# A change to a kernel

A Trainium2 kernel in raw Bass. Each change is traced through the code before it is run; then its result is given, and at the end why.

## The inputs

From the reference program:

~~~python
D_MODEL = 1024
BATCH = 1
SEQ = 256
DEPTH = 2
DEC_BATCH = 8
DEC_SEQ = 1
PAST_LEN = 2048
PAGE_SIZE = 128
RWKV_HEADS = 8
RWKV_HEAD_DIM = 64
RWKV_WIDTH = RWKV_HEADS * RWKV_HEAD_DIM
DECAY_LORA = 64
ICLR_LORA = 64
GATE_LORA = 128
GN_EPS = 64e-5
MLA_HEADS = 8
QK_NOPE_DIM = 64
QK_ROPE_DIM = 32
V_HEAD_DIM = 64
MLA_WIDTH = MLA_HEADS * V_HEAD_DIM
Q_LORA = 256
KV_LORA = 128
ROPE_THETA = 10000.0
MLA_SCALE = (QK_NOPE_DIM + QK_ROPE_DIM) ** -0.5
Q_BLOCK = 128
RWKV_PROJ = 3 * RWKV_WIDTH + DECAY_LORA + ICLR_LORA + GATE_LORA
MLA_PROJ = Q_LORA + KV_LORA + QK_ROPE_DIM
IN_PROJ = RWKV_PROJ + MLA_PROJ
MIX_WIDTH = RWKV_WIDTH + MLA_WIDTH
N_MEM = 256
MEM_HEADS = 4
MEM_HEAD_DIM = D_MODEL // MEM_HEADS
D_FF = 2816
RMS_EPS = 1e-6
kernel_name = 'hymba_rwkv7_mla_macaron_step'
~~~

The reference program's inputs, by name, type and shape:

~~~text
x_prompt: float32 [1, 256, 1024]
x_sample: float32 [8, 1, 1024]
cache_ckv: float32 [2, 160, 128, 128]
cache_krope: float32 [2, 160, 128, 32]
state_wkv: float32 [2, 8, 8, 64, 64]
state_shift: float32 [2, 8, 1792]
cache_mem_k: float32 [2, 8, 256, 4, 256]
cache_mem_v: float32 [2, 8, 256, 4, 256]
page_table: int32 [8, 16]
mem_prompt: float32 [1, 256, 1024]
norm_ffn1: float32 [2, 1024]
ffn1_w_gate: float32 [2, 1024, 2816]
ffn1_w_up: float32 [2, 1024, 2816]
ffn1_w_down: float32 [2, 2816, 1024]
norm_mix: float32 [2, 1024]
w_in: float32 [2, 1024, 2208]
shift_mu: float32 [2, 1792]
rwkv_w0: float32 [2, 512]
rwkv_w_up: float32 [2, 64, 512]
rwkv_a0: float32 [2, 512]
rwkv_a_up: float32 [2, 64, 512]
rwkv_g_up: float32 [2, 128, 512]
rwkv_k_k: float32 [2, 512]
rwkv_k_a: float32 [2, 512]
rwkv_r_k: float32 [2, 8, 64]
rwkv_gn_w: float32 [2, 512]
rwkv_gn_b: float32 [2, 512]
mla_q_norm: float32 [2, 256]
mla_w_uq: float32 [2, 256, 768]
mla_kv_norm: float32 [2, 128]
mla_w_uk: float32 [2, 128, 8, 64]
mla_w_uv: float32 [2, 128, 8, 64]
w_out: float32 [2, 1024, 1024]
norm_cross: float32 [2, 1024]
norm_mem: float32 [2, 1024]
mem_w_q: float32 [2, 1024, 1024]
mem_w_k: float32 [2, 1024, 1024]
mem_w_v: float32 [2, 1024, 1024]
mem_w_o: float32 [2, 1024, 1024]
norm_ffn2: float32 [2, 1024]
ffn2_w_gate: float32 [2, 1024, 2816]
ffn2_w_up: float32 [2, 1024, 2816]
ffn2_w_down: float32 [2, 2816, 1024]
norm_final: float32 [1024]
~~~

## The kernel

This version passes the check below. Parts that the changes do not touch are left out, as marked.

~~~python
from contextlib import ExitStack
import numpy as np
import concourse.bass as bass
from concourse import mybir
ALU = mybir.AluOpType
ACT = mybir.ActivationFunctionType
AX = mybir.AxisListType
F32 = mybir.dt.float32
I32 = mybir.dt.int32
P = 128
DEPTH, D, SEQ, NS = 2, 1024, 256, 8
NT = SEQ + NS
KD = D // P
FF = 2816
KF = FF // P
H, HD = 8, 64
NJ = H // 2
# ... lines 18 to 20 left out
PAST, PAGE = 2048, 128
JS = PAST // P
# ... lines 23 to 30 left out
DECAY_C = float(np.exp(-0.5))
NEG = -1e30
VEC = {}
for _name, _tiles in (("ffn1", 8), ("mix", 8), ("cross", 8), ("ffn2", 8), ("mem", 8), ("mu", 14), ("w0", 4),
                      ("a0", 4), ("k_k", 4), ("k_a", 4), ("r_k", 4), ("gn_w", 4), ("gn_b", 4), ("q_norm", 2),
# ... lines 36 to 39 left out
for _name, _cols in (("ident", P), ("blk", P), ("rot", P), ("sel", 4 * P), ("cos", NT), ("sin", NT),
                     ("causal", P), ("pick", H), ("mk", 2 * CHUNK), ("mb", 2 * CHUNK), ("lvl", LEVELS * CHUNK), ("neg0", CHUNK), ("eye", CHUNK),
                     ("keep", SEQ)):
    CON[_name] = (sum(t for _, t in CON.values()), _cols)
NC_ = sum(t for _, t in CON.values())
# ... lines 45 to 47 left out
    SW[_name] = (sum(t for _, t in SW.values()), _cols)
NSW = sum(t for _, t in SW.values())
C_IN, C_OUT, C_Q, C_MEMK, C_MEMV, C_O = 0, 9, 13, 17, 21, 25
# ... lines 51 to 57 stand in the diff
class Signal:
    def __init__(self, name, sem, total, where, unit):
        self.name, self.sem, self.unit, self.where = name, sem, unit, where
        self.base, self.per = total
        self.count = {"before": 0, "layer": 0, "after": 0}
    def by(self, instruction, times=1):
        instruction.then_inc(self.sem, self.unit)
        self.count[self.where["phase"]] += times
    def grant(self, engine):
        engine.sem_inc(self.sem, self.unit)
        self.count["before"] += 1
    def at(self, k):
        phase = self.where["phase"]
        if phase == "before":
            return self.sem, self.unit * k
        if phase == "after":
            return self.sem, self.unit * (self.base + DEPTH * self.per + k)
        return self.sem, self.where["layer"] * (self.unit * self.per) + (k + self.base) * self.unit
class Milestone:
    def __init__(self, shared, place):
        self.shared, self.place = shared, place
    def by(self, instruction):
        self.shared.by(instruction)
        self.place = self.shared.count["layer"]
    def at(self, k):
        return self.shared.at(self.place)
MILESTONES = {
    "tensor_milestones": "ckv_turned qs_ready snew_ready stats_turned weights_turned sv_turned so_turned gn_mean bonus_ready gn_var "
                         "gate_up",
    "vector_milestones": "cq_ready ckv_ready kr_ready qs_out s_gaps s_weights s_picked kk_raw logw_ready sv_ready state_ready so_ready so_out "
                         "rkr_ready centred bonus_out memg_ready ms_less_max "
                         "ms_prob_ready",
    "scalar_milestones": "kk_squared decay_ready iclr_ready sv_decay sv_tok_ready s_shares gd_ready gn_squared gate_out ms_exp_ready",
}
MILESTONE_OF = {name: shared for shared, names in MILESTONES.items() for name in names.split()}
class Chain:
    def __init__(self, engine, done):
        self.engine, self.done = engine, done
    def __call__(self, instruction, signal=None):
        signal = signal or self.done
        signal.by(instruction)
        events = 1 if isinstance(signal, Milestone) else signal.count[signal.where["phase"]]
        self.engine.wait_ge(*signal.at(events))
class Region:
    def __init__(self, tensor, start, end):
        self.tensor, self.at, self.end = tensor, start, end
    def take(self, *dims, parts=P):
        n = int(np.prod(dims))
        assert self.at + n <= self.end, (self.at, n, self.end)
        ap = self.tensor[0:parts, self.at:self.at + n]
        self.at += n
        if len(dims) > 1:
            names = "abcd"[:len(dims)]
            ap = ap.rearrange(f"p ({' '.join(names)}) -> p {' '.join(names)}",
                              **{x: d for x, d in zip(names[1:], dims[1:])})
        return ap
def build(nc, t, totals):
# ... lines 115 to 117 left out
    def signal(name):
        if name in MILESTONE_OF:
            if name not in milestones:
                milestones[name] = Milestone(signal(MILESTONE_OF[name]), totals.get(name, 1))
            return milestones[name]
        if name not in signals:
            unit = 16 if "loaded" in name or "spread" in name or name == "stored" else 1
            signals[name] = Signal(name, ctx.enter_context(nc.semaphore(name)), totals.get(name, (0, 0)), where, unit)
        return signals[name]
    def sbuf(name, shape, dtype=F32):
        return ctx.enter_context(nc.sbuf_tensor(name, shape, dtype))
    with ctx:
        ctx.enter_context(nc.allow_non_contiguous_dma("small strided pieces"))
        bank = [ctx.enter_context(nc.psum_tensor(f"bank{i}", [P, 512], F32)) for i in range(8)]
        con = sbuf("con", [P, NC_])
        vectors = sbuf("vectors", [P, DEPTH * NV + KD])
        vec = sbuf("vec", [P, NV])
        ones = sbuf("ones", [P, P])
        xT = sbuf("xT", [P, KD, NT])
        hT = sbuf("hT", [P, KD, NT])
        sq = sbuf("sq", [P, KD, NT])
        rstd = sbuf("rstd", [P, NT])
        next_gain = sbuf("next_gain", [P, KD])
        ring_a = sbuf("ring_a", [P, 2, 2, KD, P])
        ring_b = sbuf("ring_b", [P, 2, KF, P])
        ring_c = sbuf("ring_c", [P, C_SLOTS, 2 * D])
        shift0 = sbuf("shift0", [P, RW, NS])
        small = sbuf("small", [P, NSW])
# ... lines 146 to 149 left out
        vec_dram = nc.dram_tensor("sample_vectors", (6, NS, H * HD), F32, kind="Internal").ap()
        out_dram = nc.dram_tensor("sample_outputs", (NS, H * HD), F32, kind="Internal").ap()
        def c(name, *dims):
            at, n = CON[name]
            ap = con[:, at:at + n]
            return ap if not dims else ap.rearrange("p (a b) -> p a b", a=dims[0])
        def v(name, k=0):
            at, _ = VEC[name]
            return vec[:, at + k:at + k + 1]
# ... lines 159 to 167 left out
        r = Region(arena, 0, ARENA)
# ... lines 169 to 176 left out
        kr_group = r.take(4, SEQ)
# ... lines 178 to 191 left out
        record = [r.take(JS, REC) for _ in range(2)]
        r = Region(arena, prob_at, prob_at + 5 * 512)
# ... lines 194 to 196 left out
        r = Region(arena, MIX, MIX + 2 * (NT + 1) + NT + QT * NT + NT)
        s_prob = r.take(2, 512)
        s_pt = r.take(2, JS, H)
        r = Region(arena, kr_group_at, prob_at)
# ... lines 201 to 209 left out
        r = Region(arena, MIX, ARENA)
        AR = r.take(NJ, 2, SEQ)
        Bt = r.take(NJ, SEQ)
        Kt = r.take(NJ, SEQ)
        dex = r.take(NJ, SEQ)
        dinv = r.take(NJ, SEQ)
        din = r.take(NJ, SEQ)
# ... lines 217 to 230 left out
        r = Region(ring_b[:].rearrange("p u k n -> p (u k n)"), 0, 2 * KF * P)
        logw = r.take(NJ, NT)
        cum = r.take(NJ, SEQ)
        iclr = r.take(NJ, NT)
        kk = r.take(NJ, NT)
        w1 = r.take(NJ, NT)
# ... lines 237 to 251 stand in the diff
        bonus = r.take(NJ, NT)
        e1 = r.take(NJ, NT)
        e2 = r.take(NJ, NT)
        mixT = hT
# ... lines 256 to 262 stand in the diff
            entry = b * JS + j
            page = engine.value_load(page_table[0:1, bass.ds(entry, 1)])
            loaded.by(engine.dma_start(at, t["pages"][layer, page]), times)
        r = Region(arena, 0, ARENA)
# ... lines 267 to 272 left out
        m_prob_t = r.take(MH, 2, SEQ)
# ... lines 274 to 279 left out
        def mem_slot(b):
            home = (ring_b[:].rearrange("p u k n -> p (u k n)") if b < 2 else
                    ring_a[:].rearrange("p u g k n -> p (u g k n)"))
            return home[:, KD * NM * (b % 2):KD * NM * (b % 2 + 1)] if b < 4 else mem_far[:, b - 4, :]
        SCORE_BANKS = (4, 5, 0, 1)
        def mm(out, lhsT, rhs, start=True, stop=True):
            return nc.tensor.matmul(out, lhsT, rhs, start=start, stop=stop)
# ... lines 287 to 289 left out
        def wait_apart(engine, *waits):
            for s, value in waits:
                engine.wait_ge(s, value)
            if engine.engine in kept:
                engine.reg_alu(kept[engine.engine], kept[engine.engine], 16 * 3, ALU.bitwise_and)
# ... lines 295 to 297 left out
        def use_register(engine):
            engine.wait_ge(signal("inputs_loaded").sem, engine.snap(kept[engine.engine]))
        block = ctx.enter_context(nc.Block())
        @block.sync
        def _(sp):
            where["phase"] = "before"
            loaded = signal("inputs_loaded")
            loaded.by(sp.dma_start(vectors[:], t["vectors"]))
            loaded.by(sp.dma_start(xT[:], t["x"]))
            loaded.by(sp.dma_start(page_table[:], t["page_table"]))
            def ffn(f, layer):
                gu, down = t[f"ffn{f + 1}_gu"], t[f"ffn{f + 1}_down"]
                with sp.Fori(0, KF // 2) as i:
                    for u in range(2):
                        sp.wait_ge(*signal(f"gu_used{u}").at(f * (KF // 2) + i))
                        signal(f"gu_loaded{u}").by(
                            sp.dma_start(ring_a[:, u], gu[layer, 2 * i + u]), KF // 2)
                sp.wait_ge(loaded.sem, 16 * 3)
                with sp.Fori(0, KD // 2) as i:
                    for u in range(2):
                        sp.wait_ge(*signal(f"down_used{u}").at(f * (KD // 2) + i))
                        signal(f"down_loaded{u}").by(
                            sp.dma_start(ring_b[:, u], down[layer, 2 * i + u]), KD // 2)
                    if f == 0:
                        for b in range(2):
                            for n in range(4):
                                j = 4 * i + n
                                load_page(sp, signal(f"past_loaded{b}"), layer, b, j,
                                          record[b][:, bass.ds(j, 1), :].rearrange("p a f -> p (a f)"), KD // 2)
            def used(n):
                for first, name in ((C_O, "cross_ready"), (C_MEMV, "v_ready"), (C_MEMK, "kt_ready"),
                                    (C_Q, "mq_ready"), (C_OUT, "mix_ready"), (C_IN, "proj_ready")):
                    if n >= first:
                        return signal(name).at(2 * (n - first) + 2)
            def blocks(layer):
# ... lines 333 to 346 stand in the diff
                        sp.dma_start(ring_c[:, n % C_SLOTS], t["blocks"][layer, n]))
                    if n == C_OUT + 1:
                        for b in range(4):
                            if b == 0:
                                sp.wait_ge(*signal("operands_ready").at(2))
                            if b == 2:
                                sp.wait_ge(*signal("so_ready").at(1))
                                sp.wait_ge(*signal("stored").at(4))
                            signal(f"mem_k_loaded{b}").by(
                                sp.dma_start(mem_slot(b), t["mem_k"][layer, b].rearrange("p a b -> p (a b)")))
            where["phase"] = "layer"
            with sp.Fori(0, DEPTH) as layer:
# ... lines 359 to 363 left out
        def _(pool):
            chain = Chain(pool, signal("pool_step"))
# ... lines 366 to 369 left out
            with pool.Fori(0, DEPTH) as layer:
                where["layer"] = layer
                wait_apart(pool, signal("mix_added").at(0),
                           signal("cross_added").at(0))
                signal("small_loaded").by(pool.dma_start(small[:], t["small"][layer]))
# ... lines 375 to 382 stand in the diff
                stored.by(pool.dma_start(t["o_shift"][layer], shift_out))
                wait_apart(pool, signal("sv_tok_ready").at(1))
                signal("sv_spread").by(
                    pool.dma_start(vec_dram.rearrange("n b f -> (n b) f"), sv_tok[0:6 * NS, :]))
                wait_apart(pool, signal("sv_spread").at(1))
                for n in range(6):
                    src = vec_dram[n].rearrange("b (h k) -> (b h) k", h=H)
                    src = src.rearrange("p (o k) -> p o k", o=1).broadcast_to([NS * H, 2, HD])
# ... lines 391 to 396 stand in the diff
                def mask(ap):
                    return ap.rearrange("p (o n) -> p o n", o=1).broadcast_to([P, H, CHUNK])
# ... lines 399 to 401 left out
                wait_apart(pool, (signal("constants_loaded").sem, 16))
                for T in range(2):
                    wait_apart(pool, signal("mb_out").at(T + 1))
                    keep_level(T, 1)
                    chain(nc.gpsimd.tensor_tensor(XT[T], compact(T), mask(c("lvl", LEVELS)[:, 0, :]), ALU.mult))
                    chain(nc.gpsimd.tensor_tensor(XT[T], XT[T], mask(c("eye")), ALU.add), signal("xt_begun"))
# ... lines 408 to 412 left out
                stored.by(pool.dma_start(t["o_wkv_s"][layer], S.rearrange("p a b -> p (a b)")))
# ... lines 414 to 440 left out
            stored.by(pool.dma_start(t["y"], hT[:]))
            wait_apart(pool, stored.at(1))
        @block.tensor
        def _(pe):
            def sum_squares(into=6, memory=False):
                signal("sumsq_ready").by(mm(bank[into][:, 0:NT], ones[:], mem_squares if memory else squares))
            def keep_warm(times):
                for _ in range(times):
                    mm(bank[7][:, 0:NT], ones[:], con[:, 0:NT])
            def ffn(f):
                def gate_of(u, at, times, first=False):
                    pe.wait_ge(*signal(f"gu_loaded{u}").at(at + 1))
                    pe.wait_ge(*signal(f"gate_scaled{u}").at(at))
                    for k in range(KD):
                        if first:
                            pe.wait_ge(*signal("h_ready").at((24 if f else 0) + k + 1 - KD))
                        last = mm(bank[u][:, 0:NT], ring_a[:, u, 0, k, :], hT[:, k, :], k == 0, k == KD - 1)
                    signal(f"gate_ready{u}").by(last, times)
                def up_of(u, at, times):
                    pe.wait_ge(*signal(f"hidden_ready{u}").at(at))
                    for k in range(KD):
                        last = mm(bank[2 + u][:, 0:NT], ring_a[:, u, 1, k, :], hT[:, k, :], k == 0, k == KD - 1)
                    signal(f"gu_used{u}").by(last, times)
# ... lines 464 to 489 left out
            def block_of(n):
                pe.wait_ge(*signal(f"block_loaded{n % C_SLOTS}").at(n // C_SLOTS + 1))
                return ring_c[:, n % C_SLOTS, :]
            def project(first, tile, n, rhs, ready, width=NT, h=None):
# ... lines 494 to 496 left out
                w = ring_c[:, blk % C_SLOTS, :].rearrange("p (u k n) -> p u k n", u=2, k=KD)
# ... lines 498 to 503 left out
            def gate(n):
# ... lines 505 to 511 left out
                signal("wa_ready").by(mm(bank[6 + n % 2][:, 0:NT], sw("wa_up")[64 * i:64 * i + 64, j * P:j * P + P],
                                         lora[64 * i:64 * i + 64, :]))
            def key_norm(j):
# ... lines 515 to 520 left out
                signal("kk_norm").by(mm(bank[6 + j % 2][:, 0:NT], c("blk"), w2[:, j, :]))
            def mixing():
                pe.wait_ge(signal("constants_loaded").sem, 16)
# ... lines 524 to 566 left out
                for h in range(H):
# ... lines 568 to 571 left out
                    signal("qlat_ready").by(mm(bank[h % 4][:, 0:NT], uk[o0:o0 + NOPE, h // 2, :],
# ... lines 573 to 576 left out
                for g in range(4):
                    last = mm(spread[:, :, g, :], sel[:, g, :], qr[:, :, SEQ:NT])
# ... lines 579 to 588 left out
            def attention():
# ... lines 590 to 619 left out
                def turn_vectors():
                    wait_apart(pe, signal("sv_ready").at(1))
                    for j in range(NJ):
                        last = tp(bank[7][0:6 * NS, j * P:j * P + P], sv[:, j, :, :].rearrange("p n b -> p (n b)"))
                    signal("sv_turned").by(last)
# ... lines 625 to 632 stand in the diff
                        mm(bank[0][32 * g:32 * g + H, 0:512], queries(SEQ + b, qlat),
                           pages(b, g)[:, :, 0:CL], True, False)
                    for q in range(4):
# ... lines 636 to 647 left out
                def values(b):
# ... lines 649 to 655 left out
                    signal("pv_ready").by(last)
                units = len(UNITS)
                pe.wait_ge(*signal("qs_out").at(1))
                pe.wait_ge(*signal("qlat_out").at(H))
                for m in range(NS + LAG):
# ... lines 661 to 666 stand in the diff
                        turn(b)
                    if 0 < m <= units:
                        prompt_turn(m - 1)
                    if b >= 0:
# ... lines 671 to 678 stand in the diff
                        mm(new, kr[:, SEQ:NT], qr_group[:, 0], False, True)
                        signal("snew_ready").by(tp(bank[6][0:NS, 128:128 + CL], ckv[:, SEQ:NT]))
                wait_apart(pe, signal("s_exp_ready").at(NS))
                pe.wait_ge(*signal("pt_out").at(NS))
                tp(bank[2][0:NS, 0:P], s_bias)
                signal("stats_turned").by(tp(bank[2][0:NS, P:2 * P], s_sum))
                keep_warm(4)
                wait_apart(pe, signal("s_weights").at(1))
                signal("weights_turned").by(
                    tp(bank[2][:, 2 * P:2 * P + NS], s_wide.rearrange("p g r h -> p (g r h)"), NS))
                pe.wait_ge(*signal("s_picked").at(1))
                wait_apart(pe, signal("o_rows").at(NS))
                out = bank[0][:, 0:NS * H]
# ... lines 692 to 697 left out
            def rwkv():
                keep_warm(10)
# ... lines 700 to 702 left out
                keep_warm(2)
# ... lines 704 to 727 left out
            def add(out, lhsT, rhs, start=False, stop=False):
# ... lines 729 to 735 left out
            def solve():
                def span(T, cc):
                    return slice(T * P + CHUNK * cc, T * P + CHUNK * cc + CHUNK)
                def pairs(T, b0, src):
                    for j, o, cc in each_tile():
                        out = bank[b0 + o][rows_of(cc), j * P:j * P + P].rearrange("p (a t) -> p a t", a=2)
                        last = mm(out, src[rows_of(o), j, span(T, cc)], AR[rows_of(o), j, :, span(T, cc)])
# ... lines 743 to 748 left out
                def turn(T, kind, b):
                    src = (AR[:, :, 0, :], Bt, Kt, p[:, 8:12, :])[kind]
                    for j in range(NJ):
                        last = tp(bank[b][:, j * P:j * P + P], src[:, j, T * P:T * P + P])
# ... lines 753 to 1020 left out
        def _(act):
            chain = Chain(act, signal("act_step"))
            def run(out, in_, func=ACT.Copy, done=None, **more):
                chain(nc.scalar.activation(out, in_, func, **more), signal(done) if done else None)
            def root(ap):
                k = signal("root_ready").count[where["phase"]] + 1
                act.wait_ge(*signal("inverse_ready").at(k))
                run(ap, ap, ACT.Sqrt, "root_ready")
            def root_of_norm(width=NT):
                run(spare[:, 0:1], spare[:, 0:1], ACT.Sqrt)
                root(rstd[:, 0:width])
# ... lines 1032 to 1038 left out
            def mixing():
                act.wait_ge(*signal("proj_out").at(3))
                run(sq[:, 0:QT, :].rearrange("p a b -> p (a b)"), cq.rearrange("p a b -> p (a b)"),
                    ACT.Square, "mla_sq_ready")
                run(sq[:, QT, :], ckv, ACT.Square, "mla_sq_ready")
                root(mla_r[:, 0, :])
                root(mla_r[:, 1, :])
                act.wait_ge(*signal("shifted").at(1))
                run(lora[0:64, :], p[0:64, 12, :], ACT.Tanh, "lora_ready")
                run(lora[64:P, :], p[64:P, 12, :], ACT.Copy, "lora_ready")
                for i in range(2 * NJ):
                    act.wait_ge(*signal("wa_ready").at(i + 1))
                    run((iclr if i % 2 else w1)[:, i // 2, :], bank[6 + i % 2][:, 0:NT], done="wa_out")
                    if i == 5:
                        act.wait_ge(*signal("kk_raw").at(1))
                        run(w2.rearrange("p a b -> p (a b)"), kk.rearrange("p a b -> p (a b)"), ACT.Square, "kk_squared")
                for j in range(NJ):
                    run(w1[:, j, :], w1[:, j, :], ACT.Sigmoid, bias=v("w0", j),
                        done="decay_ready" if j == NJ - 1 else None)
                for j in range(NJ):
                    run(iclr[:, j, :], iclr[:, j, :], ACT.Sigmoid, bias=v("a0", j),
                        done="iclr_ready" if j == NJ - 1 else None)
# ... lines 1061 to 1063 left out
                for h in range(H):
                    act.wait_ge(*signal("qlat_ready").at(h + 1))
# ... lines 1066 to 1088 left out
                        bias=s_bias[:, b:b + 1], accum_out=s_sum[:, b:b + 1])
                units = len(UNITS)
                for m in range(NS + LAG):
# ... lines 1092 to 1097 stand in the diff
                        exponentials(m)
                    if b >= 0:
                        act.wait_ge(*signal("pv_ready").at(b + 1))
# ... lines 1101 to 1113 stand in the diff
                    act.wait_ge(*signal("omla_ready").at(j + 1))
                    run(mixT[:, NJ + j, :], bank[j][:, 0:NT], done="omla_out")
            def rwkv():
                act.wait_ge(*signal("sample_out").at(1))
                act.wait_ge(*signal("stored").at(3))
                for T in range(2):
# ... lines 1120 to 1122 left out
                    run(dinv[:, :, cols], cum[:, :, cols], ACT.Exp, scale=-1.0)
                    run(din[:, :, cols], cum[:, :, cols], ACT.Exp, "decays_ready")
# ... lines 1125 to 1162 left out
                root(e2.rearrange("p a b -> p (a b)"))
            oT_flat = oT.rearrange("p a b -> p (a b)")
            def cross():
                root_of_norm()
                root(mem_r)
# ... lines 1168 to 1235 left out
        def _(dve):
            chain = Chain(dve, signal("dve_step"))
            def out_of(done):
                return signal(done) if done else None
            def tt(out, a, b, op, done=None):
                chain(nc.vector.tensor_tensor(out, a, b, op), out_of(done))
            def ts(out, a, s1, op0, s2=None, op1=None, done=None):
                if op1 is None:
                    chain(nc.vector.tensor_scalar(out, a, s1, None, op0), out_of(done))
                else:
                    chain(nc.vector.tensor_scalar(out, a, s1, s2, op0, op1), out_of(done))
            def stt(out, a, s, b, op0, op1, done=None):
                chain(nc.vector.scalar_tensor_tensor(out=out, in0=a, scalar=s, in1=b, op0=op0, op1=op1), out_of(done))
            def copy(out, a, done=None):
                chain(nc.vector.tensor_copy(out, a), out_of(done))
# ... lines 1251 to 1260 left out
            def flat(ap):
                return ap.rearrange("p a b -> p (a b)")
            def root_of_inverse(ap):
                k = signal("inverse_ready").count[where["phase"]] + 1
                chain(nc.vector.reciprocal(ap, ap), signal("inverse_ready"))
                dve.wait_ge(*signal("root_ready").at(k))
# ... lines 1267 to 1270 left out
            def add_square(src, into, part):
                n = src.shape[-1]
                tt(sq[:, part, 0:n], src, src, ALU.mult)
                tt(into[:, 0:n], into[:, 0:n], sq[:, part, 0:n], ALU.add, "squares_added")
            def ffn(f, gain):
# ... lines 1276 to 1290 left out
                for n in range(KD):
                    u, at = n % 2, f * (KD // 2) + n // 2
                    dve.wait_ge(*signal(f"down_used{u}").at(at + 1))
                    stt(sq[:, u, :], bank[4 + u][:, 0:NT], 0.5, rstd[:], ALU.mult, ALU.mult, f"ffn_added{u}")
                    tt(xT[:, n, :], xT[:, n, :], sq[:, u, :], ALU.add)
                    ts(hT[:, n, :], xT[:, n, :], gain(n), ALU.mult, done="h_ready")
                    tt(sq[:, u, :], xT[:, n, :], xT[:, n, :], ALU.mult)
                    tt(squares, squares, sq[:, u, :], ALU.add, f"part_added{u}")
            def mixing():
                dve.wait_ge(signal("constants_loaded").sem, 16)
# ... lines 1301 to 1305 left out
                def evict(n):
                    dve.wait_ge(*signal("proj_ready").at(n + 1))
# ... lines 1308 to 1311 left out
                rooted = signal("root_ready").at(signal("inverse_ready").count["layer"] + 1)
                rooted_too = signal("root_ready").at(signal("inverse_ready").count["layer"] + 2)
                for i, n in enumerate((QT * P, CL)):
                    dve.wait_ge(*signal("mla_sum_ready").at(i + 1))
                    ts(mla_r[:, i, :], bank[4 + i][:, 0:NT], 1.0 / n, ALU.mult, RMS_EPS, ALU.add)
                    chain(nc.vector.reciprocal(mla_r[:, i, :], mla_r[:, i, :]), signal("inverse_ready"))
# ... lines 1318 to 1320 left out
                for k in range(QT):
                    stt(cq[:, k, :], cq[:, k, :], v("q_norm", k), mla_r[:, 0, :], ALU.mult, ALU.mult,
                        "cq_ready" if k else None)
                dve.wait_ge(*rooted_too)
                stt(ckv, ckv, v("kv_norm"), mla_r[:, 1, :], ALU.mult, ALU.mult, "ckv_ready")
# ... lines 1326 to 1328 left out
                tt(kr, kr, diff, ALU.add, "kr_ready")
                dve.wait_ge(*signal("small_loaded").at(2))
                for n, j in enumerate(MIXED):
                    src = ptmp[:, n % 2, :]
                    tt(diff[:, 0:SEQ], src[:, 0:SEQ], src[:, 1:SEQ + 1], ALU.subtract)
                    tt(diff[:, SEQ:NT], shift0[:, j, :], src[:, SEQ + 1:NT + 1], ALU.subtract)
                    stt(p[:, j, :], diff, v("mu", j), src[:, 1:NT + 1], ALU.mult, ALU.add)
                    copy(shift_out[:, j, :], src[:, SEQ:NT + 1], "shifted")
                    if n == 0:
                        for g in range(4):
                            copy(kr_group[32 * g:32 * g + 32, g, :], kr[32 * g:32 * g + 32, 0:SEQ])
                    if NJ <= j < 2 * NJ:
                        i = j - NJ
                        ts(kk[:, i, :], kc[:, i, :], v("k_k", i), ALU.mult, done="kk_raw" if i == NJ - 1 else None)
                    if n in (9, 11):
# ... lines 1344 to 1360 stand in the diff
                    dve.wait_ge(*signal("rot_ready").at(g + 2))
# ... lines 1362 to 1370 stand in the diff
                    copy(qr_group[rows, g, :, :], bank[7][rows, 0:64].rearrange("p (h b) -> p h b", h=H),
                         "qs_out" if g == 3 else None)
                def row_maxima(u):
# ... lines 1374 to 1380 left out
                    if qt:
                        copy(pr[:, :, 0:P], ps[:, :, 0:P])
                    tt(pr[:, :, n - P:n], ps[:, :, n - P:n], over(c("causal"), P, nh, P), ALU.add, "score_out")
                    largest(stat[:, 2 * (u % 2), 0:nh], pr)
                    ts(stat[:, 2 * (u % 2), 0:nh], stat[:, 2 * (u % 2), 0:nh], -MLA_SCALE, ALU.mult,
                       done="score_max_ready")
                def normalise(u):
                    qt, _, nh = UNITS[u]
                    n = (qt + 1) * P
                    pr = prob[:, u % 2, :].rearrange("p (h k) -> p h k", h=nh)
                    dve.wait_ge(*signal("exp_ready").at(u + 1))
# ... lines 1392 to 1408 stand in the diff
                    if b >= 0:
                        dve.wait_ge(*signal("s_ready").at(b + 1))
                        largest(s_bias[:, b:b + 1], bank[0][:, 0:512])
                        ts(s_bias[:, b:b + 1], s_bias[:, b:b + 1], -MLA_SCALE, ALU.mult, done="s_bias_ready")
                    if m < units:
                        row_maxima(m)
                    if b >= 0:
                        dve.wait_ge(*signal("pt_ready").at(b + 1))
                        if b >= 2:
                            dve.wait_ge(*signal("pv_ready").at(b - 1))
                        copy(s_pt[:, b % 2, :, :].rearrange("p (i g) h -> p i g h", i=4),
                             bank[2][:, 0:512].rearrange("p (i g r h) -> p i g r h", i=4, g=4, r=4)[:, :, :, 0, :],
# ... lines 1421 to 1432 stand in the diff
                           over(ident[0:NS, 0:NS], NS, H, NS), ALU.mult)
                        total(s_ext[:, SLOTS, :], s_new)
                        ts(s_ext[:, SLOTS, :], s_ext[:, SLOTS, :], -MLA_SCALE, ALU.mult)
# ... lines 1436 to 1442 stand in the diff
                chain(nc.vector.tensor_reduce(s_best, s_ext.rearrange("p a h -> p h a"), AX.X, ALU.min))
                tt(s_share, over(s_best, NS, SLOTS + 1, H), s_ext, ALU.subtract, "s_gaps")
# ... lines 1445 to 1447 left out
                chain(nc.vector.reciprocal(s_best, s_best))
# ... lines 1449 to 1451 left out
                dve.wait_ge(*signal("weights_turned").at(1))
                tt(s_pick, over(c("pick"), P, NS, H), last_dim(bank[2][:, 2 * P:2 * P + NS], P, NS, H), ALU.mult,
# ... lines 1454 to 1461 stand in the diff
                def by_key(n):
                    return over(svb[:, n, :], *full)
                if s == 0:
                    dve.wait_ge(*signal("svb_loaded").at(7))
                    dve.wait_ge(*signal("state_loaded").at(1))
                    tt(St, S, by_key(3), ALU.mult)
                if s == 1:
                    total(skk, St)
                if s == 2:
                    tt(S, S, by_key(1), ALU.mult)
                if s == 3:
                    tt(St, last_dim(skk, *full), by_key(4), ALU.mult)
                if s == 4:
                    tt(S, S, St, ALU.subtract)
                if s == 5:
                    tt(St, last_dim(svv, *full), by_key(2), ALU.mult)
                if s == 6:
                    tt(S, S, St, ALU.add, "state_ready")
                if s == 7:
                    tt(St, S, by_key(0), ALU.mult)
                if s == 8:
                    total(so, St, "so_ready")
            def rwkv():
                dve.wait_ge(*signal("omla_out").at(NJ))
                dve.wait_ge(*signal("stored").at(3))
                for T in range(2):
                    cols = slice(T * P, T * P + P)
                    tt(dex[:, :, cols], cum[:, :, cols], logw[:, :, cols], ALU.subtract, "decays")
                for T in range(2):
                    cols = slice(T * P, T * P + P)
                    dve.wait_ge(*signal("decays_ready").at(T + 1))
                    tt(AR[:, :, 0, cols], kk[:, :, cols], dex[:, :, cols], ALU.mult)
                    tt(AR[:, :, 1, cols], rr[:, :, cols], din[:, :, cols], ALU.mult)
                    tt(Bt[:, :, cols], iclr[:, :, cols], dinv[:, :, cols], ALU.mult, "operands_ready")
# ... lines 1496 to 1501 left out
                def begin(T):
# ... lines 1503 to 1506 left out
                    tt(X[T], X[T], over(c("eye"), P, H, CHUNK), ALU.add, "x_out")
                masked(0)
                begin(0)
                for T in range(2):
                    cols = slice(T * P, T * P + P)
                    tt(Kt[:, :, cols], kc[:, :, cols], dinv[:, :, cols], ALU.mult, "operands_ready")
# ... lines 1513 to 1520 left out
                for n in range(1, LEVELS):
                    for T in range(2):
                        k = 2 * (n - 1) + T + 1
                        if n < LEVELS - 1:
                            dve.wait_ge(*signal("x_ready").at(k))
# ... lines 1526 to 1531 stand in the diff
                for n in range(4):
                    T, cc = n // 2, n % 2
                    rows = slice(CHUNK * cc, CHUNK * cc + CHUNK)
                    if n:
                        dve.wait_ge(*signal("u_ready").at(n))
                    else:
# ... lines 1538 to 1544 stand in the diff
                    tt(Z[n + 1], bank[6][:, 0:512], flat(dcm[n]), ALU.mult, "z_out")
                dve.wait_ge(*signal("so_turned").at(1))
                copy(oT[:, :, SEQ:NT], bank[5][:, 0:NJ * NS].rearrange("p (a b) -> p a b", a=NJ), "so_out")
                dve.wait_ge(*signal("rwkv_out").at(4))
                tt(flat(e1), flat(rr), flat(kc), ALU.mult)
                for j in range(NJ):
                    ts(e1[:, j, :], e1[:, j, :], v("r_k", j), ALU.mult, done="rkr_ready" if j == NJ - 1 else None)
                dve.wait_ge(*signal("gn_mean").at(1))
                for j in range(NJ):
                    stt(oT[:, j, :], bank[j][:, 0:NT], -1.0 / HD, oT[:, j, :], ALU.mult, ALU.add,
                        "centred" if j == NJ - 1 else None)
                dve.wait_ge(*signal("bonus_ready").at(1))
                for j in range(NJ):
                    tt(bonus[:, j, :], bank[4 + j][:, 0:NT], vv[:, j, :], ALU.mult,
                       "bonus_out" if j == NJ - 1 else None)
                dve.wait_ge(*signal("gn_var").at(1))
                for j in range(NJ):
                    ts(e2[:, j, :], bank[j][:, 0:NT], 1.0 / HD, ALU.mult, GN_EPS, ALU.add)
                root_of_inverse(flat(e2))
                dve.wait_ge(*signal("gate_out").at(1))
                for j in range(NJ):
                    stt(oT[:, j, :], oT[:, j, :], v("gn_w", j), e2[:, j, :], ALU.mult, ALU.mult)
                    stt(oT[:, j, :], oT[:, j, :], v("gn_b", j), bonus[:, j, :], ALU.add, ALU.add)
# ... lines 1568 to 1570 left out
                for n in range(KD):
                    dve.wait_ge(*signal("mix_ready").at(n + 1))
                    tt(xT[:, n, :], xT[:, n, :], bank[4 + n % 4][:, 0:NT], ALU.add, "mix_added")
                    ts(hx[:, n, :], xT[:, n, :], v("cross", n), ALU.mult, done="h_ready")
                    add_square(xT[:, n, :], squares, n % 2)
            def cross():
# ... lines 1577 to 1579 left out
                for n in range(KD):
# ... lines 1581 to 1585 left out
                    if n == 4:
                        dve.wait_ge(*signal("sumsq_ready").at(4))
                        ts(mem_r, bank[6][:, 0:NM], 1.0 / D, ALU.mult, RMS_EPS, ALU.add)
                        rooted = signal("root_ready").at(signal("inverse_ready").count["layer"] + 1)
                        chain(nc.vector.reciprocal(mem_r, mem_r), signal("inverse_ready"))
                    if n in (5, 6):
                        if n == 5:
                            dve.wait_ge(*rooted)
                        for k in range(4 * (n - 5), 4 * (n - 5) + 4):
                            stt(memg[:, k, :], memg[:, k, :], v("mem", k), mem_r, ALU.mult, ALU.mult,
                                "memg_ready" if k == KD - 1 else None)
                def row_maxima(u):
# ... lines 1598 to 1600 left out
                    ts(m_st[:, 2 + u, 0:2], m_st[:, 2 + u, 0:2], -MEM_SCALE, ALU.mult, done="m_max_ready")
                def normalise(u):
# ... lines 1603 to 1605 left out
                    chain(nc.vector.reciprocal(total_of, total_of))
# ... lines 1607 to 1659 left out
def lay_out_constants():
    con = np.zeros((P, NC_), np.float32)
    def put(name, a):
        at, n = CON[name]
# ... lines 1664 to 1758 left out
~~~

## The check

Each version is built for the chip and then run in the instruction-level simulator with its race detector on. The run must end, and the outputs must be finite and agree with the reference within bounds. A version can fail by a data race, a semaphore race, a deadlock, NaN or inf, wrong values, a read of memory that it has not written, or a refusal by the build. The simulator fills memory that was never written with NaN and refuses most reads of bytes that still belong to an earlier tile.

## Change 1, to the kernel above

~~~diff
--- before.py
+++ after.py
@@ -51,7 +51,7 @@
 C_BLOCKS = 29
 C_SLOTS = 2
 SP_PAGES = 16
-RECORDS = 3
+RECORDS = 4
 LAG = 0
 MIXED = [12, 13, 4, 5, 6, 7, 0, 1, 2, 3, 8, 9, 10, 11]
 UNITS = [(0, 0, 4), (0, 4, 4)] + [(1, h, 2) for h in range(0, H, 2)]
@@ -237,15 +237,15 @@
         svb = r.take(6, HD)
         r = Region(ring_a[:].rearrange("p u g k n -> p (u g k n)"), 0, 4 * KD * P)
         S = r.take(32, HD)
-        w2 = Region(r.tensor, r.at, r.end).take(NJ, NT)
         St = r.take(32, HD)
-        r = Region(sq[:].rearrange("p k n -> p (k n)"), 3 * NT, KD * NT)
-        lora = r.take(NT)
+        r = Region(sq[:].rearrange("p k n -> p (k n)"), 0, KD * NT)
+        w2 = r.take(NJ, NT)
         sv = r.take(NJ, 6, NS)
         sv_tok = Region(r.tensor, 0, 3 * NT).take(NJ * P)
         svv = r.take(32)
         skk = r.take(32)
         so = r.take(32)
+        lora = Region(r.tensor, r.at, r.end).take(NT)
         so_tok = r.take(NJ * P)
         r = Region(arena, MIX, ARENA)
         gate = r.take(NJ, NT)
@@ -256,7 +256,10 @@
         def pages(b, g):
             if b % RECORDS < 2:
                 return record[b % RECORDS][:, 4 * g:4 * g + 4, :]
-            home = ring_c[:].rearrange("p s n -> p (s n)") if g < 3 else hT[:].rearrange("p k n -> p (k n)")
+            if b % RECORDS == 2:
+                home = ring_c[:].rearrange("p s n -> p (s n)") if g < 3 else hT[:].rearrange("p k n -> p (k n)")
+            else:
+                home = ring_a[:].rearrange("p u g k n -> p (u g k n)") if g < 3 else small[:]
             at = 4 * REC * (g if g < 3 else 0)
             return home[:, at:at + 4 * REC].rearrange("p (j f) -> p j f", j=4)
         def load_page(engine, loaded, layer, b, j, at, times=1):
@@ -333,14 +336,17 @@
                 for n in range(C_BLOCKS):
                     if n == C_OUT:
                         for b in range(2, NS):
-                            sp.wait_ge(*(signal("pv_ready").at(b - 2) if b > 2 else signal("proj_ready").at(18)))
+                            sp.wait_ge(*(signal("pv_ready").at(b - 3) if b > 3 else signal("proj_ready").at(18)))
                             sp.sem_inc(signal("record_free").sem, 1)
                             _, numbers = nc.values_load_multi_w_load_instructions(
                                 page_table[0:1, b * JS:b * JS + JS], engines=(mybir.EngineType.SP,))
                             for j, page in enumerate(numbers):
+                                if b == 3 and j == 12:
+                                    sp.wait_ge(*signal("qlat_ready").at(H))
+                                    sp.sem_inc(signal("record_free").sem, 1)
                                 signal(f"past_loaded{b % RECORDS}").by(
                                     sp.dma_start(pages(b, j // 4)[:, j % 4, :], t["pages"][layer, page]))
-                        sp.wait_ge(*signal("pv_ready").at(6))
+                        sp.wait_ge(*signal("pv_ready").at(7))
                         sp.sem_inc(signal("record_free").sem, 1)
                     sp.wait_ge(*(used(n - C_SLOTS) if n >= C_SLOTS else signal("cross_ready").at(0)))
                     signal(f"block_loaded{n % C_SLOTS}").by(
@@ -375,8 +381,6 @@
                 signal("small_loaded").by(pool.dma_start(shift0[:], t["shift0"][layer]))
                 wait_apart(pool, signal("ckv_ready").at(1),
                            signal("kr_ready").at(1))
-                signal("state_loaded").by(
-                    pool.dma_start(S, t["state_wkv"][layer].rearrange("b h (a v) k -> (b h a) v k", a=2)))
                 stored.by(pool.dma_start(t["o_ckv"][layer], ckv))
                 stored.by(pool.dma_start(t["o_krope"][layer], kr[0:ROPE, :]))
                 wait_apart(pool, signal("shifted").at(RW))
@@ -391,6 +395,9 @@
                     signal("svb_loaded").by(pool.dma_start(svb[:, n, :], src))
                 signal("svb_loaded").by(
                     pool.dma_start(svv, vec_dram[5].rearrange("b (g v) -> (b g) v", v=32)))
+                wait_apart(pool, signal("pv_ready").at(NS))
+                signal("state_loaded").by(
+                    pool.dma_start(S, t["state_wkv"][layer].rearrange("b h (a v) k -> (b h a) v k", a=2)))
                 wait_apart(pool, stored.at(3))
                 def compact(T):
                     return MB[T].rearrange("p o j a t -> p (o j) a t")[:, :, 0, :]
@@ -625,8 +632,7 @@
                 def queries(b, what):
                     return what[:, :, b]
                 def scores(b):
-                    early = JS if b % RECORDS < 2 else SP_PAGES
-                    wait_apart(pe, signal(f"past_loaded{b % RECORDS}").at(early + SP_PAGES * (b // RECORDS)))
+                    wait_apart(pe, signal(f"past_loaded{b % RECORDS}").at(JS * (b // RECORDS + 1)))
                     if b:
                         wait_apart(pe, signal("s_exp_ready").at(b))
                     for g in range(4):
@@ -661,6 +667,8 @@
                     b = m - LAG
                     if b >= 0:
                         scores(b)
+                    if b == NS - 1:
+                        turn_vectors()
                     if m < units:
                         prompt_scores(m)
                     if b >= 0:
@@ -671,8 +679,6 @@
                         values(b)
                     if 0 < m <= units:
                         prompt_values(m - 1)
-                    if m == 2:
-                        turn_vectors()
                     if b == 6:
                         new = bank[6][0:NS, 0:H * NS]
                         mm(new, ckv[:, SEQ:NT], qlat[:, :, SEQ:NT], True, False)
@@ -1092,6 +1098,9 @@
                     b = m - LAG
                     if b >= 0:
                         shares(b)
+                    if b == NS - 1:
+                        act.wait_ge(*signal("sv_turned").at(1))
+                        run(sv_tok[0:6 * NS, :], bank[7][0:6 * NS, 0:512], done="sv_tok_ready")
                     if 0 < m <= units:
                         turned(m - 1)
                     if m < units:
@@ -1101,13 +1110,11 @@
                         run(s_o[:, b, :], bank[4][:, 0:CL], done="o_rows")
                     if 0 < m <= units:
                         latents(m - 1)
-                    if m == 0:
+                    if m == 4:
+                        root(w2.rearrange("p a b -> p (a b)"))
+                    if m == 5:
                         act.wait_ge(*signal("logw_ready").at(1))
                         run(sv[:, :, 1, :], logw[:, :, SEQ:NT], ACT.Exp, "sv_decay")
-                        root(w2.rearrange("p a b -> p (a b)"))
-                    if m == 2:
-                        act.wait_ge(*signal("sv_turned").at(1))
-                        run(sv_tok[0:6 * NS, :], bank[7][0:6 * NS, 0:512], done="sv_tok_ready")
                 act.wait_ge(*signal("s_gaps").at(1))
                 run(s_share.rearrange("p a h -> p (a h)"), s_share.rearrange("p a h -> p (a h)"), ACT.Exp, "s_shares")
                 for j in range(NJ):
@@ -1344,17 +1351,8 @@
                         for i in range(n - 9, n - 7):
                             dve.wait_ge(*signal("kk_norm").at(i + 1))
                             ts(w2[:, i, :], bank[6 + i % 2][:, 0:NT], 1e-24, ALU.max, done="kk_norm_out")
-                    if 9 <= n < 13:
-                        i = n - 9
-                        chain(nc.vector.reciprocal(w2[:, i, :], w2[:, i, :]),
-                              signal("inverse_ready") if i == NJ - 1 else None)
                     if n + 6 < 18:
                         evict(n + 6)
-                dve.wait_ge(*signal("decay_ready").at(1))
-                ts(flat(logw), flat(w1), -DECAY_C, ALU.mult, done="logw_ready")
-                for j in range(NJ):
-                    chain(nc.vector.tensor_tensor_scan(cum[:, j, :], c("keep"), logw[:, j, 0:SEQ], 0.0,
-                                                       ALU.mult, ALU.add))
                 dve.wait_ge(*signal("ckv_turned").at(1))
                 copy(ckv_tok.rearrange("p a b -> p (a b)"), bank[6][:, 0:256])
                 for g in range(2):
@@ -1362,9 +1360,6 @@
                     tt(qr[:, g, :], qr_raw[:, g, :], c("cos"), ALU.mult)
                     tt(diff, bank[4 + g][:, 0:NT], c("sin"), ALU.mult)
                     tt(qr[:, g, :], qr[:, g, :], diff, ALU.add, "qr_ready")
-                dve.wait_ge(*signal("iclr_ready").at(1))
-                for j in range(NJ):
-                    ts(w1[:, j, :], iclr[:, j, :], -1.0, ALU.add, v("k_a", j), ALU.mult)
                 dve.wait_ge(*signal("qs_ready").at(1))
                 for g in range(4):
                     rows = slice(32 * g, 32 * g + 32)
@@ -1392,17 +1387,29 @@
                     total_of = stat[:, 2 * (u % 2) + 1, 0:nh]
                     chain(nc.vector.reciprocal(total_of, total_of))
                     tt(pr, pr, last_dim(total_of, P, nh, n), ALU.mult, "prob_ready")
-                def key_vectors():
-                    dve.wait_ge(*signal("root_ready").at(signal("inverse_ready").count["layer"]))
-                    tt(flat(kk), flat(kk), flat(w2), ALU.mult)
-                    stt(flat(kc), flat(w1), 1.0, flat(kc), ALU.add, ALU.mult)
-                def sample_vectors():
-                    tt(flat(iclr), flat(iclr), flat(kk), ALU.mult)
-                    for n, src in ((2, kc), (3, kk), (4, iclr), (5, vv)):
-                        copy(sv[:, :, n, :], src[:, :, SEQ:NT])
-                    dve.wait_ge(*signal("sv_decay").at(1))
-                    copy(sv[:, :, 0, :], rr[:, :, SEQ:NT], "sv_ready")
-                steps = {4: (0,), 5: (1,), 6: (2, 3)}
+                def prepare(m):
+                    if m < NJ:
+                        chain(nc.vector.reciprocal(w2[:, m, :], w2[:, m, :]),
+                              signal("inverse_ready") if m == NJ - 1 else None)
+                    if m == 4:
+                        dve.wait_ge(*signal("decay_ready").at(1))
+                        ts(flat(logw), flat(w1), -DECAY_C, ALU.mult, done="logw_ready")
+                        for j in range(NJ):
+                            chain(nc.vector.tensor_tensor_scan(cum[:, j, :], c("keep"), logw[:, j, 0:SEQ], 0.0,
+                                                               ALU.mult, ALU.add))
+                    if m == 5:
+                        dve.wait_ge(*signal("iclr_ready").at(1))
+                        for j in range(NJ):
+                            ts(w1[:, j, :], iclr[:, j, :], -1.0, ALU.add, v("k_a", j), ALU.mult)
+                        dve.wait_ge(*signal("root_ready").at(signal("inverse_ready").count["layer"]))
+                        tt(flat(kk), flat(kk), flat(w2), ALU.mult)
+                        stt(flat(kc), flat(w1), 1.0, flat(kc), ALU.add, ALU.mult)
+                    if m == 6:
+                        tt(flat(iclr), flat(iclr), flat(kk), ALU.mult)
+                        for n, src in ((2, kc), (3, kk), (4, iclr), (5, vv)):
+                            copy(sv[:, :, n, :], src[:, :, SEQ:NT])
+                        dve.wait_ge(*signal("sv_decay").at(1))
+                        copy(sv[:, :, 0, :], rr[:, :, SEQ:NT], "sv_ready")
                 units = len(UNITS)
                 for m in range(NS + LAG):
                     b = m - LAG
@@ -1421,12 +1428,7 @@
                              "pt_out")
                     if m < units:
                         normalise(m)
-                    if m == 0:
-                        key_vectors()
-                    if m == 1:
-                        sample_vectors()
-                    for n in steps.get(m, ()):
-                        step_samples(n)
+                    prepare(m)
                     if b == 6:
                         dve.wait_ge(*signal("snew_ready").at(1))
                         tt(s_new, bank[6][0:NS, 0:H * NS].rearrange("p (h b) -> p h b", h=H),
@@ -1436,7 +1438,6 @@
                         copy(s_tok, bank[6][0:NS, 128:128 + CL])
                         chain(nc.vector.memset(s_total[:, SLOTS, :], 1.0))
                         clear(s_wide.rearrange("p g r h -> p (g r h)"))
-                step_samples(4)
                 dve.wait_ge(*signal("stats_turned").at(1))
                 copy(s_ext[:, 0:SLOTS, :], bank[2][0:NS, 0:P].rearrange("p (g r h) -> p g r h", g=4, r=4)[:, :, 0, :])
                 copy(s_total[:, 0:SLOTS, :], bank[2][0:NS, P:2 * P].rearrange("p (g r h) -> p g r h", g=4, r=4)[:, :, 0, :])
@@ -1454,8 +1455,6 @@
                    "s_picked")
                 dve.wait_ge(*signal("s_mixed").at(1))
                 copy(olat[:, :, SEQ:NT], bank[0][:, 0:NS * H].rearrange("p (b h) -> p h b", b=NS), "sample_out")
-                for n in (5, 6):
-                    step_samples(n)
             rr, kc, vv = p[:, 0:NJ, :], p[:, NJ:2 * NJ, :], p[:, 2 * NJ:3 * NJ, :]
             def step_samples(s):
                 full = [P, 32, HD]
@@ -1526,6 +1525,7 @@
                             tt(flat(X[T]), flat(X[T]), bank[3 * T + 1][:, 0:512], ALU.subtract, "x_out")
                         dve.wait_ge(*signal("xt_ready").at(k))
                         tt(flat(XT[T]), flat(XT[T]), bank[3 * T + 2][:, 0:512], ALU.subtract, "xt_out")
+                    step_samples(n - 1)
                     if n < 5:
                         at = CHUNK * n - 1
                         tt(dcm[n - 1], over(c("blk"), P, NJ, P), din[:, :, at:at + 1].broadcast_to([P, NJ, P]), ALU.mult)
@@ -1538,7 +1538,8 @@
                         dve.wait_ge(*signal("wt_ready").at(1))
                     copy(U[T][rows, :], bank[3 * T][rows, 0:512], "u_out")
                     if n < 2:
-                        step_samples(7 + n)
+                        step_samples(5 + 2 * n)
+                        step_samples(6 + 2 * n)
                     dve.wait_ge(*signal("z_ready").at(n + 1))
                     if n == 0:
                         dve.wait_ge(*signal("tok_turned").at(10))
~~~

### Trace

1. The diff, hunk by hunk.
 - `RECORDS` goes from 3 to 4.
 - `w2` moves from `ring_a` to `sq`; `lora` moves within `sq`.
 - `pages` puts slot 3 in `ring_a` (g < 3) and `small` (g = 3).
 - The SP page loop changes its `pv_ready` indices and gains a `qlat_ready` wait.
 - Pool loads `S` later, after `pv_ready.at(NS)`.
 - `scores` waits for a new `past_loaded` count.
 - PE moves `turn_vectors` (bank 7) from m = 2 to b = 7; ACT moves the `sv_tok` copy likewise, and the `w2` root and the decay move to m = 4 and 5.
 - DVE moves its mixing tail, `key_vectors` and `sample_vectors` into `prepare(m)`.
 - The `step_samples` calls move into `rwkv`.

2. Page slots. Do the counts match? Slots 0 and 1 get 16 loads in the ffn loop (4 trips of 4). SP then loads b = 2..7 into slots 2, 3, 0, 1, 2, 3. `JS * (b // RECORDS + 1)` gives 16 for b = 0..3 and 32 for b = 4..7, which equals the loads of each slot. Reuse: b = 4 waits `pv_ready.at(1)`, which ends b = 0; b = 7 waits `pv_ready.at(4)`, which ends b = 3. `pv_ready.at(7)` ends b = 6 before `ring_c` is reloaded. These agree.

3. Slot 3's storage. Three groups of 4*REC sit at the start of `ring_a`, where `S` lies (2048 columns of 4096). The last ffn weights there were read by PE before `proj_ready.at(18)`. `S` arrives only after `wait_apart(pool, signal("pv_ready").at(NS))`, when all eight samples are read. `small` is overwritten from j = 12 after `qlat_ready.at(H)`. Which weights occupy its first 4*REC columns is in left-out lines, so whether a later-used weight lies there cannot be decided.

4. `sq` layout. NT = 264. `w2` takes 0..1056, `sv` 1056..1248, the three 32-column vectors end at 1344, `lora` takes 1344..1608 and `so_tok` 1344..1856; the row has 2112. `sv_tok` is at 0..512, over `w2`. Could ACT's `kk_squared` write overtake the PE reads of the MLA squares at 0..792? ACT first runs both `root(mla_r...)`, which wait `inverse_ready`, which DVE raises after `mla_sum_ready`. Closed by those waits. `lora` is read by the `wa_ready` matmuls, long before `so_tok` is needed.

5. `sv_tok` over `w2`. The last read of `w2` is `tt(flat(kk), flat(kk), flat(w2), ALU.mult)` in `prepare(5)`. `sv_ready` comes in `prepare(6)`, PE waits for it in `turn_vectors`, and ACT waits `sv_turned`. That chain is complete.

6. Can the new waits form a cycle? DVE raises `inverse_ready` at m = 3; ACT takes the root at the end of m = 4; DVE waits for it at m = 5. `logw_ready` comes from DVE at m = 4, ACT consumes it at m = 5, and DVE waits `sv_decay` at m = 6. PE's `turn_vectors` at m = 7 needs only DVE's m = 6, and comes after `snew_ready` was issued. ACT at m = 7 needs `sv_turned`, which PE issues before `turn(7)`. The shared counts keep their order (two MLA inversions, then `w2`). No cycle appears.

7. The removed and moved samples. With `step_samples(n - 1)` for n = 1 up, the `dcm` test `n < 5` suggests n reaches 5, giving steps 0..4; the value of LEVELS is left out. Then n = 0 gives 5 and 6, and n = 1 gives 7 and 8. Step 0 still waits `svb_loaded` and `state_loaded`. The order of the nine steps is kept.

8. Bank 7 around the moved transpose. PE at m = 7 issues `scores(7)`, then `turn_vectors()` into `bank[7][0:6 * NS, ...]`, then `turn(7)` and `values(7)`. ACT at m = 7 runs `shares(7)`, waits `sv_turned`, and reads `bank[7][0:6 * NS, 0:512]` into `sv_tok`. Who writes bank 7 next? After the loop PE waits `s_exp_ready.at(NS)` and `pt_out.at(NS)`, issues two transposes into bank 2, then `keep_warm(4)`, and that is `mm(bank[7][:, 0:NT], ...)`: all partitions, columns 0..264 of the bank ACT reads.

9. Does any wait before `keep_warm(4)` cover the ACT copy? `s_exp_ready` number 8 belongs to `shares(7)`, before the copy in ACT's order. `pt_out` number 8 is DVE's, reached through `pt_ready`, which needs no ACT event after `shares(7)`; DVE at m = 7 waits for no ACT event after the copy. ACT's next event, `o_rows` number 8, needs `pv_ready.at(8)`, so `values(7)` cannot wait on it, and PE's `o_rows.at(NS)` wait stands after `keep_warm(4)`. `s_weights`, which would cover it through `s_shares`, is also waited after. The printed `sv_tok_ready` wait is Pool's alone. The bodies of `turn` and `values` are partly left out but unchanged; nothing printed gives them such a wait.

10. Before the change the copy stood at m = 2, and later `o_rows` events, produced after it on ACT, separated it from `keep_warm(4)`. Now nothing does. The Trainium skill's PSUM page says a TensorE write and a ScalarE read of one bank and quadrant must be kept apart by a semaphore, and that the hardware does not arbitrate. PE still has perhaps sixteen or so transposes and a DVE round trip before the write, but elapsed time is not an order.

11. Weighing: the deciding fault is the unordered pair of the `keep_warm(4)` write and the ACT read of `bank[7]`, present on every schedule as a missing edge. The contents of `small` are a second, undecidable risk, which would show as wrong values afterwards. No deadlock or count error was found. The forecast is a data race on PSUM bank 7.

Verdict before the run: it fails with a data race (chance of passing: 12 in 100).

### Result

The version failed with a data race.

~~~text
PsumBankConflict: PSUM bank conflict (core 0): PE WRITE(bank7) and the earlier Activation READ(bank7) both use PSUM bank 7, partitions 0-31, and nothing orders them: the earlier instruction is Activation instruction #111 and engine PE is only synchronized with Activation instructions through #110.
Prior Instruction I-5354 : ACT Activation wait:S[tensor_milestones]>=R[Activation_tmp_5351] out=[dt.float32@sq_set:[[2112, 48], [1, 512]]] in=[dt.float32@bank7_set:[[512, 48], [1, 512]], 0, 1, 0] func=ActivationFunctionType.Copy  update:S[scalar_milestones]++1
Current Instruction I-2921 :  PE Matmult out=[dt.float32@bank7_set:[[512, 128], [1, 264]]] in=[dt.float32@con_set:[[2584, 128], [1, 264]], dt.float32@ones_set:[[128, 128], [1, 128]]] start_tensor_calc=True stop_tensor_calc=True tile_size=(128, 128) tile_position=(0, 0) 
~~~

## Trying a fix

Steps 8 to 10 already found this fault. Prior I-5354, Activation instruction #111, is the moved `sv_tok` copy reading 48 rows and 512 columns of `bank7`; I-2921 is the first matmul of `keep_warm(4)`, 264 columns wide. PE's sync ends at #110, so the repair waits for `sv_tok_ready`.

~~~diff
--- before.py
+++ after.py
@@ -689,4 +689,5 @@
                 tp(bank[2][0:NS, 0:P], s_bias)
                 signal("stats_turned").by(tp(bank[2][0:NS, P:2 * P], s_sum))
+                wait_apart(pe, signal("sv_tok_ready").at(1))
                 keep_warm(4)
                 wait_apart(pe, signal("s_weights").at(1))
~~~

The copy itself raises `sv_tok_ready`, so the wait covers #111. It cannot close a cycle: the copy needs `sv_turned`, which PE issued earlier at m = 7. Later ACT increments of the shared `scalar_milestones` follow the counted ones, so the count is safe. `turn_vectors` ran before the error, which speaks for its own ordering. What remains is the unseen content of `small` under slot 3 and the later RWKV steps; a pass is likely. Chance of passing: 81 in 100.

The patched version passed the check.

The run confirms that this wait removes the reported conflict and that the check shows no second fault; the patched version was not run on a chip. The patch cures the fault: PE now waits for the `sv_tok` copy's own event. It gives up any overlap of `keep_warm(4)` with that copy and keeps the whole change. Moving `keep_warm(4)` below the `s_weights` wait would most likely also do (not run); the DVE lines that wait for `s_shares` and raise `s_weights` are left out.

## Why change 1 failed

The deciding rule is on the Trainium skill's PSUM page: TensorE writing and ScalarE reading one bank and quadrant at once raises `PSUM_COLLISION`, with wrong data. Before the change the copy at m = 2 preceded later `shares` calls on ACT, so PE's `s_exp_ready.at(b)` wait in `scores(4)`, which needs `shares(3)`, most likely covered it already; the signal's producer is in left-out lines. A chip's result could be wrong if the two overlap, or if the write lands first (not run).

The trace in hindsight. Steps 8 and 9 decided it.

One point in step 10 is not supported: it says "later `o_rows` events" separated the old copy from `keep_warm(4)`. The printed PE wait on `o_rows` stands after that call; the printed waits that most likely covered the copy are those on `s_exp_ready`, in `scores` from b = 4 on and again before that call. An earlier `o_rows` wait, if any, is in left-out lines.

Its "sixteen or so transposes" also rests on left-out bodies and is wrong as a count of transposes.

The doubt in step 3 about `small`, which step 11 said would show as wrong values, did not show: those lines are unchanged in the patched version, whose outputs agreed with the reference in the simulator.

To carry over. When a PSUM read moves to a later loop trip, find the next TensorE write to that bank, discarded warm-up matmuls included, and check that a wait before it can be met only once the read has finished, by the read's own event or by one ordered after it. A wait on an event that the reading engine raises just before the read does not cover it.
